# A change to a kernel

A Trainium2 kernel in Tile. Each change is traced through the code before it is run; then its result is given, and at the end why.

## The inputs

From the reference program:

~~~python
D_MODEL = 1024
BATCH = 1
SEQ = 2048
DEPTH = 2
CHUNK = 64
N_META = 16
Q_BLOCK = 128
HEAD_DIM = 64
SB_HEADS = 8
MLA_HEADS = 8
MLA_NOPE = 64
MLA_ROPE = 32
MLA_V = 64
MLA_Q_RANK = 256
MLA_KV_RANK = 256
ROPE_BASE = 10000.0
SWA_HEADS = 8
SWA_KV_HEADS = 2
WINDOW = 128
WINDOW_CHUNKS = WINDOW // CHUNK
BAND_BACK = WINDOW + CHUNK
FOX_HEADS = 8
FORGET_BIAS_INIT = 3.0
A_WIDTH = SB_HEADS * HEAD_DIM
B_WIDTH = MLA_HEADS * MLA_V
C_WIDTH = SWA_HEADS * HEAD_DIM
C_KV_WIDTH = SWA_KV_HEADS * HEAD_DIM
D_WIDTH = FOX_HEADS * HEAD_DIM
EVEN_WIDTH = A_WIDTH + B_WIDTH
ODD_WIDTH = C_WIDTH + D_WIDTH
EVEN_IN = 3 * A_WIDTH + MLA_Q_RANK + MLA_KV_RANK + MLA_ROPE + EVEN_WIDTH
ODD_IN = C_WIDTH + 2 * C_KV_WIDTH + 3 * D_WIDTH + FOX_HEADS + ODD_WIDTH
N_EVEN = (DEPTH + 1) // 2
N_ODD = DEPTH // 2
DN_ALPHA = (2 * DEPTH) ** 0.25
DN_BETA = (8 * DEPTH) ** -0.25
LN_EPS = 1e-5
RMS_EPS = 1e-6
NEG = -1e30
kernel_name = 'hybrid_chunk_causal_sb_mla_swa_fox'
def setup_inputs(seed: int = 0) -> dict:
    key = jax.random.key(seed)
    ks = jax.random.split(key, 15)
    nrm = lambda k, shape, scale: jax.random.normal(k, shape, jnp.float32) * scale
    return {
        'x': nrm(ks[0], (BATCH, SEQ, D_MODEL), 1.0),
        'meta_tokens': nrm(ks[1], (N_META, D_MODEL), 1.0),
        'w_in_even': nrm(ks[2], (N_EVEN, D_MODEL, EVEN_IN), D_MODEL ** -0.5),
        'g_cq': 1.0 + nrm(ks[3], (N_EVEN, MLA_Q_RANK), 0.02),
        'g_ckv': 1.0 + nrm(ks[4], (N_EVEN, MLA_KV_RANK), 0.02),
        'w_uq': nrm(ks[5], (N_EVEN, MLA_Q_RANK, MLA_HEADS * (MLA_NOPE + MLA_ROPE)), MLA_Q_RANK ** -0.5),
        'w_ukv': nrm(ks[6], (N_EVEN, MLA_KV_RANK, MLA_HEADS * (MLA_NOPE + MLA_V)), MLA_KV_RANK ** -0.5),
        'w_out_even': nrm(ks[7], (N_EVEN, EVEN_WIDTH, D_MODEL), DN_BETA * EVEN_WIDTH ** -0.5),
        'w_in_odd': nrm(ks[8], (N_ODD, D_MODEL, ODD_IN), D_MODEL ** -0.5),
        'b_forget': FORGET_BIAS_INIT + nrm(ks[9], (N_ODD, FOX_HEADS), 0.1),
        'sink_logits': nrm(ks[10], (N_ODD, SWA_HEADS), 0.5),
        'w_out_odd': nrm(ks[11], (N_ODD, ODD_WIDTH, D_MODEL), DN_BETA * ODD_WIDTH ** -0.5),
        'ln_gain': 1.0 + nrm(ks[12], (DEPTH, D_MODEL), 0.02),
        'ln_bias': nrm(ks[13], (DEPTH, D_MODEL), 0.02),
    }
def setup_inputs(seed=0):
    import zlib
    import numpy as np
    out = dict(_drawn_inputs(seed))
    spreads = {}
    factors = {'meta_tokens': 8.0,
     'g_cq': 8.0,
     'g_ckv': 8.0,
     'w_uq': 4.824,
     'w_ukv': 4.195,
     'b_forget': 64.0,
     'sink_logits': 24.509}
    for name, (base, spread) in spreads.items():
        noise = np.random.default_rng([zlib.crc32(name.encode()), seed]).standard_normal(out[name].shape)
        drawn = base * np.exp(spread * noise) if base else spread * noise
        out[name] = __import__('jax').numpy.asarray(drawn.astype(out[name].dtype))
    for name, factor in factors.items():
        out[name] = (out[name] * factor).astype(out[name].dtype)
    return out
~~~

## The kernel

This version passes the check below. Parts that the changes do not touch are left out, as marked.

~~~python
import heapq
from collections import deque
from contextlib import ExitStack
import numpy as np
import concourse.bass as bass
import concourse.tile as tile
from concourse import mybir
from concourse.bass_isa import ReduceOp
from concourse.masks import make_identity
F32 = mybir.dt.float32
F16 = mybir.dt.float16
BF16 = mybir.dt.bfloat16
# ... lines 13 to 17 left out
D = 1024
SEQ = 2048
META = 16
NT = SEQ + META
NTILE = SEQ // 128
NBLK = 4
# ... lines 24 to 28 left out
RMS_EPS = 1e-6
TINY = 2.0 ** -20
# ... lines 31 to 38 stand in the diff
def tile_block(u):
    return 0 if u == 16 else (NTILE - 1 - u) // 4
def tile_cols(u):
    return 128 * u, (META if u == 16 else 128)
class Pow2:
# ... lines 44 to 47 left out
    def col(self):
# ... lines 49 to 91 left out
    def at(self, lag, fn):
        self.n += 1
        heapq.heappush(self.ev, (self.t + lag, self.n, fn))
    def job(self, e, ns, fn, then=None, pr=None, lat=LAT):
        self.n += 1
        heapq.heappush(self.q[e], (self.t if pr is None else pr, self.n, ns, fn, then, lat))
        if e != "P":
            self.load[e] += ns
            self.kick(e)
# ... lines 101 to 105 left out
            def end():
                self.load[e] -= ns
                self.kick(e)
                if then is not None:
                    self.at(lat, then)
            self.at(ns, end)
    def tick(self, ns):
        end = self.t + ns
# ... lines 114 to 145 left out
    def get(self, fn, k=1):
# ... lines 147 to 158 left out
def act(n, ap=False, sb=False):
    return 0.834 * n + 50.0 + (93.0 if ap else 0.0) + (42.0 if sb else 0.0)
def dve(n):
    return 1.042 * n + 69.0
# ... lines 163 to 166 left out
def body(tc, io, stop=None):
# ... lines 168 to 170 left out
class Kern:
    def __init__(self, tc, io, ctx):
        self.tc, self.nc, self.io, self.ctx = tc, tc.nc, io, ctx
# ... lines 174 to 177 left out
        self.ps = ctx.enter_context(tc.tile_pool(name="ps", bufs=2, space=PSUM))
# ... lines 179 to 202 left out
    def pool(self, es, name, bufs=1, side="left"):
        return es.enter_context(self.tc.tile_pool(name=name, bufs=bufs, side=side, reuse_waits="tile"))
# ... lines 205 to 242 left out
        done = set()
# ... lines 244 to 278 left out
    def hold(self):
        b = self.blk
        b.n += 1
        return lambda: self.unhold(b)
# ... lines 283 to 296 left out
    def poll(self, cond, fn, every=300.0):
        if cond():
            fn()
        else:
            self.f.at(every, lambda: self.poll(cond, fn, every))
    def psP(self):
        return self.ps.tile([128, 512], F32, name="psP", tag="P", bufs=2)
    def psS(self):
        return self.ps.tile([128, 512], F32, name="psS", tag="S", bufs=4)
    def psO(self):
# ... lines 307 to 312 stand in the diff
        r = self.small.tile([128, 1], F32, name="amr", tag="amr")
        self.f.job("G", 400.0, lambda: self.nc.gpsimd.partition_all_reduce(r, m, 128, ReduceOp.absmax), lambda: then(r), pr)
    def absmax(self, out, src, axis, n, then, pr=None):
        self.f.job("D", dve(n), lambda: self.nc.vector.tensor_reduce(out, src, axis=axis, op=ALU.max, apply_absolute_value=True), then, pr)
    def split(self, src, s, hi, lo, n, then=None, pr=None):
# ... lines 318 to 320 left out
            lambda: f.job("D", dve(n), lambda: nc.vector.scalar_tensor_tensor(lo, src, s, hi, ALU.mult, ALU.subtract), then, pr), pr,
        )
    def prep(self, jobs):
        nc, f = self.nc, self.f
        def load(g):
            g.st = [self.wst.tile([128, 8, 128], F32, name="wst", tag="wst") for _ in g.src]
            left = [len(g.src)]
            def got():
                left[0] -= 1
                if not left[0]:
                    amax(g)
# ... lines 332 to 336 left out
            def fn():
                for j, st in enumerate(g.st):
                    nc.vector.tensor_reduce(mm[:, j:j + 1], st[:, :, :g.width], axis=AX.XY, op=ALU.max, apply_absolute_value=True)
                if k > 1:
                    nc.vector.tensor_reduce(mm[:, 0:1], mm[:, :k], axis=AX.X, op=ALU.max)
            f.job("D", k * dve(8 * g.width), fn, lambda: self.allreduce(mm[:, 0:1], lambda r: scale(g, r), f.t + LATE), f.t + LATE)
        def scale(g, r):
            def fn():
                g.s = self.p2.from_max(r)
# ... lines 346 to 349 left out
            def got():
                left[0] -= 1
                self.swst.free()
                if not left[0]:
                    g.ready = True
                    if g.norm:
                        self.maxnorm([w[0] for w in g.w], g)
# ... lines 357 to 365 left out
    def maxnorm(self, parts, g, after=None):
        nc, f = self.nc, self.f
        mx = self.small.tile([128, 24], F32, name="nmx", tag="nmx", bufs=3)
        left = [len(parts)]
# ... lines 370 to 380 left out
            def fn():
                for kt in range(k):
                    nc.tensor.matmul(ps[:, :n], lhsT=self.ones, rhs=sq[:, kt, :n], start=kt == 0, stop=kt == k - 1)
# ... lines 384 to 386 left out
            def end():
                self.sS.free()
                left[0] -= 1
                if not left[0]:
                    f.job("D", 100.0, lambda: nc.vector.tensor_reduce(mx[:, 23:24], mx[:, :len(parts)], axis=AX.X, op=ALU.max), root)
            f.job("D", dve(n), lambda: nc.vector.tensor_reduce(mx[:, i:i + 1], ps[:, :n], axis=AX.X, op=ALU.max), end)
# ... lines 393 to 395 left out
        def fin():
            def fn():
                g.nb = self.p2.mul(r, self.p2.inv(g.s), 1.02)
                g.nready = True
                if after:
                    after()
            f.job("D", 250.0, fn)
# ... lines 403 to 409 left out
    def halves(self, t):
        return [(0, 264), (264, 264)] if t == 0 else [(0, 512)]
# ... lines 412 to 414 left out
    def mm3(self, out, kts, st, mv, n, cut=6):
        nc = self.nc
        m, done = len(kts), 0
# ... lines 418 to 424 left out
    def proj_T(self, wt, kts, col, mv, t, emit, width=128):
        for o, n in self.halves(t):
            yield from self.bank()
            ps = self.psP()
            hold = self.hold()
            yield from self.mm3(
                ps[:width, :n], kts, lambda kt, x: wt[x][:, kt, col:col + width],
                lambda kt, x: mv(x)[:, kt, o:o + n], n,
            )
# ... lines 434 to 440 stand in the diff
        nc = self.nc
        c, r = tile_cols(u)
        o = c - blk_cols(tile_block(u))[0]
        yield from self.bank()
        ps = self.psP()
        hold = self.hold()
        total = sum(g[2] for g in groups)
        acc, k = 0.0, 0
        for kt in kts:
            for x, parts in ((0, (0, 1)), (1, (0,))):
                l = mv(x)[:, kt, o:o + r]
                for y in parts:
                    col = 0
# ... lines 454 to 466 left out
        def end():
# ... lines 468 to 527 stand in the diff
        src = ps[:r, 0:128].rearrange("p (a b) -> p a b", b=64)
        nc, s = self.nc, self.vscale
        hi = lambda: nc.scalar.activation(v[:r, :, 0, :], src, AF.Copy, scale=s)
        lo = lambda: nc.vector.scalar_tensor_tensor(v[:r, :, 1, :], src, s, v[:r, :, 0, :], ALU.mult, ALU.subtract)
        return v, hi, lo
    def v_evac(self, ps, u, pr, end):
        f = self.f
        v, hi, lo = self.v_tile(ps, u)
        pr.V[u] = v
        p = f.t - EARLY
        def fin():
            end()
            if u == 16:
                self.vm_tile(pr)
        f.job("A", act(128), hi, lambda: f.job("D", dve(128), lo, fin, p), p)
    def vm_tile(self, pr):
        nc, f = self.nc, self.f
        vm = self.vp.tile([128, 128], F16, name="vm", tag="vm", bufs=2)
        v = pr.V[16]
        def go():
# ... lines 548 to 554 stand in the diff
        e = self.sg.tile([128, 256], F32, name="ge", tag="sg")
        g = self.gp.tile([128, 128], F32, name="g", tag="g")
        src = ps[:r, col:col + 128]
        p = f.t - EARLY
        def fn():
            nc.vector.tensor_scalar(e[:r, :128], e[:r, :128], 1.0, 3e38, ALU.add, ALU.min)
            nc.vector.reciprocal(e[:r, :128], e[:r, :128])
            nc.vector.scalar_tensor_tensor(g[:r], src, fq[:r], e[:r, :128], ALU.mult, ALU.mult)
# ... lines 563 to 586 left out
    def qk(self, ps, hd, u, spans, Q, KV, mask=None):
# ... lines 588 to 592 left out
        for j, (kb, ko, w, o) in enumerate(spans):
# ... lines 594 to 607 left out
        end = c + w + (META if meta else 0)
# ... lines 609 to 617 left out
    def pv(self, it, pcol, hd, ch, first, last, done):
        e = Bag()
        e.it, e.pcol, e.hd, e.ch, e.first, e.last, e.done = it, pcol, hd, ch, first, last, done
        e.nt = ch[1] // 128
        e.meta = ch[2]
        e.hb = e.meta and hd == 1
        e.ready = False
        e.pr = self.f.t
        p = it.pack
        if p is None or p.hd != hd or p.nt + e.nt > 4:
            p = it.pack = Bag()
            p.it, p.hd, p.nt, p.es, p.t, p.asked, p.wait, p.pr = it, hd, 0, [], None, False, [], e.pr
# ... lines 630 to 636 left out
        p.left = len(p.es)
# ... lines 638 to 643 left out
        e.P, e.ready = P, True
# ... lines 645 to 648 left out
    def pv_go(self, e):
# ... lines 650 to 654 left out
        p.hb = p.es[-1].hb
# ... lines 656 to 668 left out
                self.shl.get(lambda: self.pv_tile(p, self.hl.tile([128, 1152], F16, name="hl", tag="hl")))
        go = lambda: self.pv_hi(e)
        if e.meta and it.hm == 0:
            it.hmq.append(lambda: self.pv_wait(p, go))
        else:
            self.pv_wait(p, go)
    def pv_wait(self, p, fn):
        if p.nb and p.t is None:
            p.wait.append(fn)
# ... lines 678 to 683 left out
        for fn in p.wait:
# ... lines 685 to 689 left out
        for fn in q:
# ... lines 691 to 698 left out
        def hi():
            if e.nt:
                nc.scalar.copy(t[:r, a:a + w], e.P[:r, e.pcol:e.pcol + w])
            if e.meta:
                nc.scalar.copy(mb[:, :, e.hd, :], src)
# ... lines 704 to 708 left out
            def fn():
                if e.nt:
                    eng.tensor_tensor(t[:r, a + w:a + 2 * w], e.P[:r, e.pcol:e.pcol + w], t[:r, a:a + w], ALU.subtract)
                if e.meta:
                    eng.tensor_tensor(mb[:, :, 2 + e.hd, :], src, mb[:, :, e.hd, :], ALU.subtract)
# ... lines 714 to 723 left out
    def pv_tr(self, p):
        r = p.it.r
        p.p = self.pt.tile([128, 9, 128], F16, name="pt", tag="pt")
# ... lines 727 to 730 left out
        def got():
            (self.shm if p.hb else self.shl).free()
            p.ready = True
            self.pump_mul()
        ns = DMAT if p.nb > 2 else 700.0
        self.f.job("S", ns, tr, got, p.pr, DLAT)
    def pump_mul(self):
        while self.mulq and self.mulq[0].ready:
            it = self.mulq[0].it
            if it.po is None:
# ... lines 741 to 743 left out
                        self.sO.get(self.got_o)
                    return
# ... lines 746 to 752 stand in the diff
        self.mulq[0].it.po = self.psO()
        self.pump_mul()
    def pv_mul(self, x):
        nc, it, p, r = self.nc, x.it, x.p, x.it.r
        for e in x.es:
            nt, hd = e.nt, e.hd
# ... lines 759 to 767 left out
    def pv_end(self, p):
        self.spt.free()
        if p.hb:
            p.it.mix()
    def new_item(self, pr, u):
        it = Bag()
        it.u, it.r, it.pr = u, tile_cols(u)[1], pr
# ... lines 775 to 778 left out
    def store_mixed(self, m, u, pair, done):
        nc, f = self.nc, self.f
        c, r = tile_cols(u)
# ... lines 782 to 788 stand in the diff
        while pr.fm is None or pr.VM is None:
# ... lines 790 to 793 left out
        def mix():
            m = self.mx.tile([128, 128], F32, name="mixed", tag="mixed")
            def fn():
                nc.vector.scalar_tensor_tensor(m[:r], it.po[:r], pr.fm[:r], pr.G[u][:r], ALU.mult, ALU.mult)
# ... lines 798 to 804 left out
        for hd in range(2):
# ... lines 806 to 823 left out
        r, pr = it.r, it.pr
# ... lines 825 to 837 left out
        both = [2]
# ... lines 839 to 845 left out
                f.job("D", dve(n), lambda: nc.vector.tensor_tensor(pc[:r, :n], ps[:r, :n], pc[:r, :n], ALU.mult), mulled, e.pr)
# ... lines 847 to 861 left out
        for hd in range(2):
# ... lines 863 to 908 left out
        sc, nsc = it.pr.sc, it.pr.nsc
        pr = es[0].pr
        st = self.small.tile([128, 8], F32, name="smt", tag="smt")
        def fn():
            m = mx[:r, 0:1]
            if nmx > 1:
                nc.vector.tensor_reduce(st[:r, 0:1], mx[:r, :nmx], axis=AX.X, op=ALU.max)
                m = st[:r, 0:1]
            nc.vector.tensor_scalar(st[:r, 1:2], m, nsc[:r], 10.0, ALU.mult, ALU.add)
# ... lines 918 to 928 left out
        def fn():
            for hd in range(2):
                sl = slice(64 * hd, 64 * hd + 64)
                nc.vector.scalar_tensor_tensor(m[:r, sl], it.po[:r, sl], it.rs[hd][:r], pr.G[u][:r, sl], ALU.mult, ALU.mult)
# ... lines 933 to 938 left out
    def ablock(self, tiles, item):
        def gen(n):
            left = [len(tiles)]
            def done():
# ... lines 943 to 945 left out
            for u in tiles:
                yield from item(u, done)
        return gen
    def need(self, kb, qb):
        def fn(m):
            if m >= 16:
                return -1
# ... lines 953 to 961 stand in the diff
        self.sg = P("sg", 2)
        self.kp = P("kp", kp)
        self.vp = P("vp", vp)
        self.qp = P("qp", qp)
        self.gp = P("gp", gp)
        self.shl, self.spt, self.shm = Slots(hl), Slots(pt), Slots(2)
    def load_x(self, es):
        nc, f, io = self.nc, self.f, self.io
        xp = self.pool(es, "xst", 1)
        st = [xp.tile([128, 8, blk_cols(t)[1]], F32, name=f"xst{t}") for t in range(NBLK)]
        mx = self.small.tile([128, 8], F32, name="xmx", tag="xmx", bufs=1)
# ... lines 973 to 975 left out
        left = [2 * NBLK]
# ... lines 977 to 981 left out
        def scale(r):
            def fn():
                self.sx = self.xn.s = self.p2.from_max(r)
            f.job("D", 250.0, fn, lambda: [spl(t) for t in range(NBLK)])
        def spl(t):
            k = [8]
            def got():
# ... lines 989 to 1002 left out
                def got(t=t, half=half):
                    self.absmax(mx[:, 2 * t + half:2 * t + half + 1], st[t][:, 4 * half:4 * half + 4, :], AX.XY, 2048, amaxed)
                nc.sync.dma_start(out=st[t][:, 4 * half:4 * half + 4, :], in_=io["xT"][:, 4 * half:4 * half + 4, c0:c0 + wd])
                f.at(XLOAD * (2 * t + half + 1) + 2000, got)
    def phase_sb(self):
        nc, io, f = self.nc, self.io, self.f
        es = ExitStack()
# ... lines 1010 to 1033 left out
        def units(pr):
            g = pr.g
            def fn():
                pr.ug = self.p2.mul(self.sx, g["g"].s, QS)
                pr.uv = self.p2.mul(self.sx, g["v"].s, QS)
                pr.ugm = self.p2.mul(self.sx, g["m"].s, QS)
                pr.isg = self.p2.inv(pr.ug, QS)
                pr.isgm = self.p2.inv(pr.ugm, QS)
                self.ugm[pr.i] = pr.ugm
            def fin():
                b = [self.p2.mul(self.xn.nb, g[n].nb) for n in "vgm"]
                self.um[pr.i], pr.fm = self.mix_units(b[0], b[1], pr.uv, pr.ug)
                self.bgm[pr.i] = b[2]
# ... lines 1047 to 1050 left out
            def fn():
                iqk = self.p2.inv(self.p2.mul(g["q"].s, g["k"].s))
                isx2 = self.p2.inv(self.p2.mul(self.sx, self.sx))
                pr.scp = self.p2.mul(iqk, isx2, 2.0 ** 50 * HD ** -0.5)
                pr.scn = self.p2.scal(pr.scp, -1.0)
            f.job("D", 500.0, fn, None, f.t - EARLY)
        def evac(pr, ps, u, end):
            c, r = tile_cols(u)
            p = f.t - EARLY
            v, hi, lo = self.v_tile(ps, u)
            sg = self.sg.tile([128, 256], F32, name="sg", tag="sg")
            g = self.gp.tile([128, 128], F32, name="g", tag="g")
            g2 = self.gp.tile([128, 128], F32, name="g2", tag="g2", bufs=3)
            pr.V[u] = v
            pr.G[u] = g
            def act_():
                hi()
                nc.scalar.activation(sg[:r, 0:128], ps[:r, 128:256], AF.Sigmoid, scale=pr.isg[:r])
                nc.scalar.activation(sg[:r, 128:256], ps[:r, 256:384], AF.Sigmoid, scale=pr.isgm[:r])
            def dve_():
                lo()
                nc.vector.scalar_tensor_tensor(g[:r], ps[:r, 128:256], QS, sg[:r, 0:128], ALU.mult, ALU.mult)
# ... lines 1073 to 1079 stand in the diff
        def pblock(p, t):
            pr = pairs[p]
            def gen():
# ... lines 1083 to 1090 left out
                for u in self.tiles_of(t):
                    yield from self.proj_tok(
                        [(g[n].w[0], 0, 128) for n in "vgm"], u, self.hmv(t), range(8),
                        lambda ps, end, u=u: evac(pr, ps, u, end),
                    )
                if t == 3:
                    self.prep([pairs[p + 1].g[n] for n in "mkq"] if p < 3 else [cqg[1], krg])
# ... lines 1098 to 1107 stand in the diff
            pr = pairs[p]
            for t in range(NBLK):
                A.append(self.ablock(self.tiles_of(t), lambda u, d, pr=pr: self.sb_item(pr, u, d)))
                P.append(pblock(p, t))
        P += [self.cq_block(t, cqg, krg) for t in range(NBLK)]
        self.mla_weights()
        self.drive(A, P, self.need(5, 2))
        f.flush()
        es.close()
    def mla_weights(self):
        self.gg = self.const.tile([128, 4], F32, name="gg")
        self.dma(self.gg, self.io["gl"])
        self.wq = [self.wm.tile([128, 2, 1024], F16, name=f"wuq{x}") for x in range(2)]
        self.wk = [self.wm.tile([128, 2, 1024], F16, name=f"wukv{x}") for x in range(2)]
# ... lines 1122 to 1124 left out
    def mla_prep(self):
        nc, io, f = self.nc, self.io, self.f
        def one(i, n, dst):
# ... lines 1128 to 1131 left out
            def got():
                left[0] -= 1
                if not left[0]:
                    f.job("D", 2 * dve(1024) + 1500, amax, lambda: self.allreduce(mm[:, 0:1], scale))
# ... lines 1136 to 1141 left out
                def fn():
                    g.s = self.p2.from_max(r)
# ... lines 1144 to 1147 left out
            def fin():
                self.swst.free()
                left[1] -= 1
                if not left[1]:
                    g.ready = True
# ... lines 1153 to 1161 left out
        self.fk = p2.mul(u, p2.inv(uk), 2.0 ** -24)
# ... lines 1163 to 1167 left out
        nc, io, f = self.nc, self.io, self.f
# ... lines 1169 to 1203 left out
                def got():
                    self.shl.free()
                    for x in range(2):
                        self.dma(io["cqT"][x][:, :, c:c + r], pt[:, 4 * x:4 * x + 4, :r])
                    self.dma(io["krT"][:, c:c + r], pt[:64, 8, :r], self.spt.free)
# ... lines 1209 to 1249 left out
    def phase_mla(self):
        nc, io, f = self.nc, self.io, self.f
        es = ExitStack()
        self.work_pools(es, "m", gp=2)
        self.rows = self.pool(es, "rowm", 3)
# ... lines 1255 to 1260 stand in the diff
        pairs = []
        for p in range(NPAIR):
            pr = Bag()
            pr.i = 4 + p
            pr.V, pr.G, pr.Q, pr.KV, pr.cum = {}, {}, {}, {}, None
            pr.VM = None
            pr.sc, pr.nsc = self.msc, self.mnsc
# ... lines 1268 to 1278 left out
        for p, pr in enumerate(pairs):
# ... lines 1280 to 1282 left out
        def load_cq(m):
            if m >= 16:
                return
            c0, wd = blk_cols(m % 4)
            cqt[m] = [cqp.tile([128, 4, 528], F16, name=f"cqt{x}", tag=f"cqt{x}") for x in range(2)]
            cqn[m] = 0
            def got():
                cqn[m] += 1
            for x in range(2):
                self.dma(cqt[m][x][:, :, :wd], io["cqT"][x][:, :, c0:c0 + wd], got)
        load_cq(0)
# ... lines 1294 to 1301 stand in the diff
            yield from self.until(lambda: len(tl) == 2)
            qr[t] = [qrp.tile([128, 528 if t == 0 else 512], F16, name=f"qr{x}{t}", tag=f"qr{x}{t}") for x in range(2)]
            left = [2 * len(self.halves(t))]
            hold = self.hold()
            def add():
                f.job("G", 1200.0, lambda: nc.gpsimd.tensor_tensor(rq[0][:, :wd], rq[0][:, :wd], rq[1][:, :wd], ALU.add),
                      lambda: f.job("A", act(wd, sb=True), lambda: nc.scalar.copy(qr[t][0][:, :wd], rq[0][:, :wd]), lo))
            def lo():
                f.job("D", dve(wd), lambda: nc.vector.tensor_tensor(qr[t][1][:, :wd], rq[0][:, :wd], qr[t][0][:, :wd], ALU.subtract),
                      lambda: [fin(), hold()])
            for x in range(2):
                def ev(ps, o, n, end, x=x):
                    def got():
                        end()
                        left[0] -= 1
                        if not left[0]:
                            add()
                    f.job("D", dve(n), lambda: nc.vector.scalar_tensor_tensor(
                        rq[x][:, o:o + n], ps[:, :n], 2.0 ** -24, tb[x][:, o:o + n], ALU.mult, ALU.mult), got, f.t - EARLY)
                yield from self.proj_T(self.wq, kts, 512 + 256 * x + 64 * p, lambda y: cq[y][:, 0:2, :], t, ev)
        def pblock(p, t):
            pr = pairs[p]
            c0, wd = blk_cols(t)
            def gen():
                m = 4 * p + t
                yield from self.until(lambda: cqn[m] == 2)
                cq = cqt[m]
                load_cq(m + 1)
                g = self.gp.tile([128, 4, 128], F32, name="gl4", tag="gl4")
                gm = self.gp.tile([16, 128], F32, name="glm", tag="glm", bufs=1) if t == 0 else None
                hold = self.hold()
                def scale():
                    f.job("G", gps(512), lambda: nc.gpsimd.tensor_scalar(g, g, pr.fg, None, ALU.mult), hold)
                    if gm is not None:
                        f.job("G", gps(128), lambda: nc.gpsimd.tensor_scalar(gm, gm, pr.fg[:16], None, ALU.mult))
                if t == 0:
                    self.dma(gm, io["gm"][p, SEQ:NT, :])
                    pr.G[16] = gm
                self.dma(g, io["gm"][p, c0:c0 + 512, :].rearrange("(a b) d -> b a d", b=128),
# ... lines 1341 to 1387 stand in the diff
                        [(self.wk, 512 + 128 * p, 128)], u, lambda y: cq[y][:, 2:4, :], kts,
# ... lines 1389 to 1391 left out
        A, P = [], []
# ... lines 1393 to 1402 left out
    def wo_absmax(self, layer):
        nc, io, f = self.nc, self.io, self.f
# ... lines 1405 to 1407 left out
        def one(kt):
            st = self.wst.tile([128, 8, 128], F32, name="wst", tag="wst").rearrange("p a b -> p (a b)")
            m = self.small.tile([128, 1], F32, name="amx", tag="amx")
            def scale(r):
                self.swst.free()
                def fn():
                    so[kt] = self.p2.from_max(r)
                    if len(so) == 8:
                        g.s = so
# ... lines 1417 to 1421 left out
        nc, io, f = self.nc, self.io, self.f
        g = self.wog
        sc = {}
        left = [8]
# ... lines 1426 to 1435 left out
            def got():
                self.swst.free()
                left[0] -= 1
                if not left[0]:
                    g.ready = True
# ... lines 1441 to 1446 left out
        nc, io, f = self.nc, self.io, self.f
        es = ExitStack()
# ... lines 1449 to 1454 left out
        self.blk = Bag()
        self.blk.n, self.blk.fn = 1, None
# ... lines 1457 to 1459 left out
            def got(x, r):
                rs[x] = r
                if len(rs) == 2:
                    f.job("D", 600.0, bounds)
# ... lines 1464 to 1479 left out
            def got():
                b.ready += 1
# ... lines 1482 to 1496 left out
                def fn():
                    nc.vector.scalar_tensor_tensor(xt[:r, sl], ps[:r], g.iU[:r], xt[:r, sl], ALU.mult, ALU.add)
                    nc.vector.bn_stats(st[:r, 6 * hf:6 * hf + 6], xt[:r, sl])
# ... lines 1500 to 1544 left out
        nc, io, f = self.nc, self.io, self.f
# ... lines 1546 to 1556 left out
        left = [5]
        def got(end):
            end()
            left[0] -= 1
            if not left[0]:
                f.job("A", 3 * act(NT) + 2600, logs, lambda: f.job("D", 8000.0, sums, self.srow.free))
# ... lines 1563 to 1565 left out
                f.job("D", dve(n), lambda: nc.vector.tensor_scalar(
                    z[:32, c0 + o:c0 + o + n], ps[:32, :n], box[0][:32], cs[:, 5:6], ALU.mult, ALU.add), lambda: got(end))
# ... lines 1568 to 1585 left out
    def phase_fox(self):
        nc, io, f = self.nc, self.io, self.f
        es = ExitStack()
# ... lines 1589 to 1607 left out
            def fn():
                ug = self.p2.mul(self.sh, g["g"].s, QS)
                uv = self.p2.mul(self.sh, g["v"].s, QS)
                pr.nisg = self.p2.scal(self.p2.inv(ug, QS), -1.0)
                b = [self.p2.mul(self.nh, g[n].nb) for n in "vg"]
                self.um[pr.i], fm = self.mix_units(b[0], b[1], uv, ug)
                pr.fq = self.p2.scal(fm, QS * E15)
# ... lines 1615 to 1617 left out
            def fn():
                pr.uqk = self.p2.mul(self.p2.mul(self.sh, g["q"].s, QS), self.p2.mul(self.sh, g["k"].s, QS), HD ** 0.5)
                pr.sc = self.p2.inv(pr.uqk)
                pr.nsc = self.p2.scal(pr.sc, -1.0)
# ... lines 1622 to 1632 left out
        def pblock(p, t):
            pr = pairs[p]
            def gen():
# ... lines 1636 to 1646 left out
                for u in self.tiles_of(t):
# ... lines 1648 to 1658 left out
                        pr.G[u] = self.gate_exp(ps, r, 128, pr.nisg, pr.fq, pr.G, half)
                    yield from self.proj_tok([(g[n].w[0], 0, 128) for n in ("vg" if u < 16 else "v")], u, self.hmv(t), range(8), ev)
# ... lines 1661 to 1672 stand in the diff
        A, P = [], []
        for p in range(NPAIR):
            pr = pairs[p]
            for t in range(NBLK):
                A.append(self.ablock(
                    self.tiles_of(t, False), lambda u, d, pr=pr: self.sm_item(pr, u, (self.mask["fox"], 128), d),
                ))
                P.append(pblock(p, t))
# ... lines 1681 to 1690 stand in the diff
        self.work_pools(es, "w", kp=4, vp=17, pt=3, gp=8)
        self.rows = self.pool(es, "roww", 5)
# ... lines 1693 to 1695 left out
        self.vscale = QS
        self.lobias = 0.0
        gk, gv = self.group(io["w1"][24]), self.group(io["w1"][25], norm=True)
        pairs = []
        KV, sh = {}, Bag()
# ... lines 1701 to 1714 left out
        def units(pr):
            p, g = pr.p, pr.g
            bias = [bp.tile([128, 512], F32, name=f"bias{hd}", tag=f"bias{hd}") for hd in range(2)]
            def fn():
# ... lines 1719 to 1727 left out
                heads = (p, 4 + p)
                pr.bias, pr.snk = bias, []
                for hd in range(2):
                    x = self.p2.scal(pr.uqk, 2.0 ** -(heads[hd] + 1))
                    nc.vector.scalar_tensor_tensor(bias[hd], tab[0], x, tab[1], ALU.mult, ALU.add)
                    pr.snk.append(self.p2.mul(sink[:, heads[hd]:heads[hd] + 1], pr.uqk))
            f.job("D", 2600.0, fn, lambda: self.poll(lambda: self.wog.s is not None, lambda: self.wo_split(1)) if p == 3 else None, f.t - EARLY)
        def pblock(p, t):
            pr = pairs[p]
            def gen():
# ... lines 1738 to 1745 stand in the diff
                if t == 0:
# ... lines 1747 to 1755 stand in the diff
                    yield from self.proj_tok([(g["g"].w[0], 0, 128)], u, self.hmv(t), range(8), ev)
            return gen
        A, P = [], []
        for p in range(NPAIR):
            pr = pairs[p]
            for t in range(NBLK):
# ... lines 1762 to 1766 left out
    def swa_item(self, pr, u, KV, sh, done):
# ... lines 1768 to 1770 left out
        nt = nw // 128
# ... lines 1772 to 1782 left out
        left = [2]
# ... lines 1784 to 1786 left out
            def sc():
                nc.vector.tensor_tensor_reduce(row[:, 0:nw], ps[:, 0:nw], pr.bias[hd][:, 0:nw], 1.0, -3e38, ALU.add, ALU.max, st[:, 0:1])
                mbias = pr.bias[hd][:, 256 + META * (15 - u):256 + META * (16 - u)]
                nc.vector.tensor_tensor_reduce(row[:, nw:n], ps[:, nw:n], mbias, 1.0, -3e38, ALU.add, ALU.max, st[:, 1:2])
                nc.vector.tensor_copy(row[:, n:n + 1], pr.snk[hd])
                nc.vector.tensor_copy(st[:, 2:3], pr.snk[hd])
                nc.vector.tensor_reduce(st[:, 3:4], st[:, 0:3], axis=AX.X, op=ALU.max)
                nc.vector.tensor_scalar(st[:, 4:5], st[:, 3:4], pr.nsc, 10.0, ALU.mult, ALU.add)
# ... lines 1795 to 1804 left out
            def hi():
                nc.scalar.copy(hl[:, o:o + nw], row[:, :nw])
                nc.scalar.copy(mb[:, :, hd, :], src)
            def lo():
                d, g = dve(nw + 60), gps(nw + 60)
                eng, name, ns = (nc.vector, "D", d) if f.load["D"] + d < f.load["G"] + g else (nc.gpsimd, "G", g)
                def fn():
                    eng.tensor_tensor(hl[:, o + nw:o + 2 * nw], row[:, :nw], hl[:, o:o + nw], ALU.subtract)
                    eng.tensor_tensor(mb[:, :, 2 + hd, :], src, mb[:, :, hd, :], ALU.subtract)
                f.job(name, ns, fn, after, pri)
# ... lines 1815 to 1822 left out
            p = self.pt.tile([128, 9, 128], F16, name="pt", tag="pt")
# ... lines 1824 to 1841 left out
        it.hl = self.hl.tile([128, 1152], F16, name="hl", tag="hl")
        for hd in range(2):
# ... lines 1844 to 1851 left out
def _host(inputs):
    f = lambda n: np.asarray(inputs[n], dtype=np.float32)
    x = np.concatenate([f("meta_tokens"), f("x")[0]], 0)[::-1]
    A = {"xr": x}
# ... lines 1856 to 1860 left out
    qa, ka, va, cq, ckv, kr, gate = np.split(w, np.cumsum([512, 512, 512, 256, 256, 32]), axis=1)
# ... lines 1862 to 1908 left out
    A["ropeq"] = np.stack([np.tile(cc.T, (4, 1)), np.tile(ss.T, (4, 1))])
    rk = np.zeros((2, 128, 17, 32), np.float32)
    for j, tb in enumerate((cc, ss)):
# ... lines 1912 to 1933 left out
def kernel(**inputs):
# ... lines 1935 to 1937 left out
    A = _host(inputs)
    io, arrays = {}, {}
    for n, a in A.items():
        arrays[f"in_{n}_dram"] = a
        io[n] = nc.dram_tensor(f"in_{n}_dram", a.shape, F32, kind="ExternalInput").ap()
    for n, (s, d) in _SCRATCH.items():
        io[n] = nc.dram_tensor(f"tmp_{n}_dram", s, d).ap()
    io["out"] = nc.dram_tensor("out_0_dram", (SEQ, D), F32, kind="ExternalOutput").ap()
# ... lines 1946 to 1949 left out
~~~

## The check

Each version is built for the chip and then run in the instruction-level simulator with its race detector on. The run must end, and the outputs must be finite and agree with the reference within bounds. A version can fail by a data race, a semaphore race, a deadlock, NaN or inf, wrong values, a read of memory that it has not written, or a refusal by the build. The simulator fills memory that was never written with NaN and refuses most reads of bytes that still belong to an earlier tile. Tile gives a tile its slot at its first write; tiles of one tag take their slots in the order in which the code first writes them, while other ready work may be reordered; a deadlock over slots is found when the kernel is built.

## Change 1, to the kernel above

~~~diff
--- before.py
+++ after.py
@@ -31,8 +31,8 @@
 BIG = 2.0 ** 100
 E15 = 2.0 ** 15
 QS = 2.0 ** -25
-LAT, DMA, DMAT, DLAT = 70.0, 560.0, 1180.0, 2000.0
-EARLY, LATE, XLOAD = 3000.0, 20000.0, 4000.0
+LAT, DMA, DMAT, DLAT = 70.0, 650.0, 1240.0, 1700.0
+EARLY, LATE, XLOAD, SLACK = 3000.0, 20000.0, 4000.0, 1500.0
 def blk_cols(t):
     c0 = SEQ - 512 * (t + 1)
     return c0, (528 if t == 0 else 512)
@@ -307,6 +307,8 @@
         return self.ps.tile([128, 128], F32, name="psO", tag="O", bufs=2)
     def dma(self, out, in_, then=None, lat=DLAT, pr=None, eng=None):
         self.f.job("S", DMA, lambda: self.nc.sync.dma_start(out=out, in_=in_), then, pr, lat)
+    def adma(self, out, in_, then=None, lat=DLAT, pr=None):
+        self.f.job("A", 180.0, lambda: self.nc.scalar.dma_start(out=out, in_=in_), then, pr, lat)
     def pdma(self, out, in_, then=None, lat=DLAT, pr=None):
         self.f.job("G", 1050.0, lambda: self.nc.gpsimd.dma_start(out=out, in_=in_), then, pr, lat)
     def allreduce(self, m, then, pr=None):
@@ -434,7 +436,8 @@
             def end(hold=hold):
                 self.sP.free()
                 hold()
-            self.f.at(LAT, lambda ps=ps, o=o, n=n, end=end: emit(ps, o, n, end))
+            blk = self.blk
+            self.f.at(LAT, lambda ps=ps, o=o, n=n, end=end: self.late(blk, lambda: emit(ps, o, n, end)))
     def hmv(self, t):
         return lambda x: self.hT[x][t]
     def proj_tok(self, groups, u, mv, kts, emit, cut=12):
@@ -468,60 +471,52 @@
             self.sP.free()
             hold()
         self.f.at(LAT, lambda: emit(ps, end))
-    def evac_hl(self, ps, hi, lo, scale, n, mid, end):
+    def heads(self, wt, kts, col, mv, t, scale, his, los, extra=()):
         nc, f = self.nc, self.f
-        pr = f.t - EARLY
-        def second():
-            mid()
-            f.job("D", dve(n), lambda: nc.vector.scalar_tensor_tensor(lo, ps, scale, hi, ALU.mult, ALU.subtract), end, pr)
-        f.job("A", act(n), lambda: nc.scalar.activation(hi, ps, AF.Copy, scale=scale), second, pr)
-    def hl_block(self, wt, kts, col, mv, t, X, Y, scale, hi, lo):
-        parts = self.halves(t)
-        left = [len(parts), len(parts)]
         def emit(ps, o, n, end):
-            def mid():
+            pr = f.t - EARLY
+            left = [2]
+            hold = self.hold()
+            def both():
                 left[0] -= 1
                 if not left[0]:
-                    hi()
-            def fin():
-                left[1] -= 1
-                if not left[1]:
-                    lo()
-                end()
-            self.evac_hl(ps[:, :n], X[:, o:o + n], Y[:, o:o + n], scale, n, mid, fin)
+                    end()
+            def hi():
+                for x in range(2):
+                    nc.scalar.activation(his[x][:, o:o + n], ps[64 * x:64 * x + 64, :n], AF.Copy, scale=scale)
+            def lo():
+                for x in range(2):
+                    nc.vector.scalar_tensor_tensor(
+                        los[x][:, o:o + n], ps[64 * x:64 * x + 64, :n], scale, his[x][:, o:o + n], ALU.mult, ALU.subtract
+                    )
+            def copies():
+                for d, s in extra:
+                    nc.vector.tensor_copy(d[:, o:o + n], s[:, o:o + n])
+            ap = not isinstance(scale, float)
+            def second():
+                f.job("D", 2 * dve(n), lo, end, pr)
+                if extra:
+                    f.job("D", len(extra) * (0.4 * n + 69.0), copies, hold, pr)
+                else:
+                    hold()
+            f.job("A", 2 * act(n, ap), hi, second, pr)
         yield from self.proj_T(wt, kts, col, mv, t, emit)
-    def copies(self, lst, pr=None, then=None):
-        left = [len(lst)]
-        hold = self.hold()
-        def got():
-            left[0] -= 1
-            if not left[0]:
-                hold()
-                if then:
-                    then()
-        return lambda: [self.dma(o, i, got, pr=self.f.t - EARLY) for o, i in lst]
-    def q_block(self, wt, kts, col, mv, t, out, scale=QS):
-        _, wd = blk_cols(t)
-        X = self.xy.tile([128, 528], F16, name="qx", tag="X")
-        Y = self.xy.tile([128, 528], F16, name="qy", tag="Y")
+    def late(self, blk, fn):
+        b, self.blk = self.blk, blk
+        fn()
+        self.blk = b
+    def q_block(self, wt, kts, col, mv, t, scale=QS):
         qa = self.qp.tile([128, 528], F16, name="qa", tag="qa")
         qb = self.qp.tile([128, 528], F16, name="qb", tag="qb")
-        out += [qa, qb, X, Y]
-        hi = self.copies([(qa[0:64, :wd], X[0:64, :wd]), (qb[64:128, :wd], X[64:128, :wd])])
-        lo = self.copies([(qa[64:128, :wd], Y[0:64, :wd]), (qb[0:64, :wd], Y[64:128, :wd])])
-        yield from self.hl_block(wt, kts, col, mv, t, X, Y, scale, hi, lo)
-    def k_block(self, wt, kts, col, mv, t, out, scale=QS):
-        _, wd = blk_cols(t)
-        X = self.xy.tile([128, 528], F16, name="kx", tag="X")
-        kl = self.kp.tile([128, 528], F16, name="kl", tag="kl")
-        ka = self.kp.tile([128, 528], F16, name="ka", tag="ka")
-        kb = self.kp.tile([128, 528], F16, name="kb", tag="kb")
-        out += [ka, kb, kl]
-        hi = self.copies([
-            (ka[0:64, :wd], X[0:64, :wd]), (ka[64:128, :wd], X[0:64, :wd]),
-            (kb[0:64, :wd], X[64:128, :wd]), (kb[64:128, :wd], X[64:128, :wd]),
-        ])
-        yield from self.hl_block(wt, kts, col, mv, t, X, kl, scale, hi, lambda: None)
+        yield from self.heads(wt, kts, col, mv, t, scale, (qa[0:64], qb[64:128]), (qa[64:128], qb[0:64]))
+        self.q = (qa, qb)
+    def k_block(self, wt, kts, col, mv, t, scale=QS):
+        ka, kb, kl = [self.kp.tile([128, 528], F16, name=n, tag=n) for n in ("ka", "kb", "kl")]
+        yield from self.heads(
+            wt, kts, col, mv, t, scale, (ka[0:64], kb[64:128]), (kl[0:64], kl[64:128]),
+            ((ka[64:128], ka[0:64]), (kb[0:64], kb[64:128])),
+        )
+        self.k = (ka, kb, kl)
     def v_tile(self, ps, u):
         r = tile_cols(u)[1]
         v = self.vp.tile([128, 2, 2, 64], F16, name="vt", tag="vt")
@@ -548,7 +543,7 @@
             pr.VM = vm
             for j in range(8):
                 hd, part = j % 2, j // 4
-                self.dma(vm[16 * j:16 * j + 16, 64 * hd:64 * hd + 64], v[:META, hd, part, :], pr=f.t - EARLY)
+                self.adma(vm[16 * j:16 * j + 16, 64 * hd:64 * hd + 64], v[:META, hd, part, :], pr=f.t - EARLY)
         f.job("G", 200.0, lambda: nc.gpsimd.memset(vm, 0.0), go, f.t - EARLY)
     def gate_exp(self, ps, r, col, isg, fq, out, end, first=None):
         nc, f = self.nc, self.f
@@ -746,7 +741,7 @@
                 self.sO.take()
                 it.po = self.psO()
             p = self.mulq.popleft()
-            self.f.job("P", 87.0 * p.nt + (56.0 if p.hb else 0.0), lambda p=p: self.pv_mul(p), lambda p=p: self.pv_end(p), p.pr)
+            self.f.job("P", 104.0 * p.nt + (56.0 if p.hb else 0.0), lambda p=p: self.pv_mul(p), lambda p=p: self.pv_end(p), p.pr)
     omul = False
     def got_o(self):
         self.omul = False
@@ -782,7 +777,7 @@
         t = self.mx.tile([128, 2, 128], F16, name="mxd", tag="mxd")
         def lo():
             f.job("G", gps(128), lambda: nc.gpsimd.tensor_tensor(t[:r, 1, :], m[:r], t[:r, 0, :], ALU.subtract),
-                  lambda: self.dma(self.io["mx"][c:c + r, pair], t[:r], done))
+                  lambda: f.at(SLACK, lambda: self.dma(self.io["mx"][c:c + r, pair], t[:r], done)))
         f.job("A", act(128, sb=True), lambda: nc.scalar.copy(t[:r, 0, :], m[:r]), lo)
     def sb_item(self, pr, u, done):
         nc, f = self.nc, self.f
@@ -953,9 +948,8 @@
             k = 4 * ((m - kb) // 4) + 3 if m >= kb else -1
             return max(k, m - qb)
         return fn
-    def work_pools(self, es, tag, hl=3, pt=4, kp=5, vp=22, qp=2, gp=9, xy=2):
+    def work_pools(self, es, tag, hl=3, pt=4, kp=5, vp=22, qp=2, gp=9):
         P = lambda n, b: self.pool(es, n + tag, b)
-        self.xy = P("xy", xy)
         self.hl = P("hl", hl)
         self.pt = P("pt", pt)
         self.mx = P("mx", 3)
@@ -1073,7 +1067,7 @@
                 nc.vector.scalar_tensor_tensor(g2[:r], ps[:r, 256:384], QS, sg[:r, 128:256], ALU.mult, ALU.mult)
             def fin():
                 end()
-                self.dma(io["gm"][pr.i, c:c + r, :], g2[:r], pr=p)
+                f.at(SLACK, lambda: self.dma(io["gm"][pr.i, c:c + r, :], g2[:r], pr=p))
                 if u == 16:
                     self.vm_tile(pr)
             f.job("A", 3 * act(128) + 186, act_, lambda: f.job("D", 3 * dve(128), dve_, fin, p), p)
@@ -1098,10 +1092,9 @@
                 yield from self.until(lambda: g["k"].ready and g["q"].ready)
                 if t == 0:
                     qk_units(pr)
-                pr.KV[t], q = [], []
-                yield from self.k_block(g["k"].w[0], range(8), 0, self.hmv(t), t, pr.KV[t])
-                yield from self.q_block(g["q"].w[0], range(8), 0, self.hmv(t), t, q)
-                pr.Q[t] = (q[0], q[1])
+                yield from self.k_block(g["k"].w[0], range(8), 0, self.hmv(t), t)
+                yield from self.q_block(g["q"].w[0], range(8), 0, self.hmv(t), t)
+                pr.KV[t], pr.Q[t] = self.k, self.q
             return gen
         A, P = [], []
         for p in range(NPAIR):
@@ -1255,6 +1248,18 @@
         self.srow = Slots(3)
         cqp = self.pool(es, "cqp", 2)
         qrp = self.pool(es, "qrp", 1)
+        rp = self.pool(es, "rope", 1)
+        k2p = self.pool(es, "k2p", 1)
+        k2, kr3 = {}, {}
+        for t in range(NBLK):
+            c0, wd = blk_cols(t)
+            kr3[t] = k2p.tile([128, wd], F16, name=f"kr3{t}")
+            for r0 in (0, 64):
+                self.dma(kr3[t][r0:r0 + 32, :], io["krT"][32:64, c0:c0 + wd])
+            for y in range(2 if t == 0 else 1):
+                a, b = k2[t, y] = [k2p.tile([128, wd], F16, name=f"k2{n}{t}{y}") for n in "ab"]
+                for dst in (a[64:96], a[96:128], b[0:32], b[32:64]):
+                    self.dma(dst, io["krT"][0:32, c0:c0 + wd])
         self.lobias = 0.0
         self.vscale = 2.0 ** -23
         kts = range(2)
@@ -1294,8 +1299,8 @@
         qr = {}
         def rope(p, t, cq, fin):
             c0, wd = blk_cols(t)
-            tb = [self.xy.tile([128, 528], F32, name=f"ropeq{x}", tag=f"ropeq{x}", bufs=1) for x in range(2)]
-            rq = [self.xy.tile([128, 528], F32, name=f"rq{x}", tag=f"rq{x}", bufs=1) for x in range(2)]
+            tb = [rp.tile([128, 528], F32, name=f"ropeq{x}", tag=f"ropeq{x}") for x in range(2)]
+            rq = [rp.tile([128, 528], F32, name=f"rq{x}", tag=f"rq{x}") for x in range(2)]
             tl = []
             for x in range(2):
                 self.dma(tb[x][:, :wd], io["ropeq"][x][:, c0:c0 + wd], lambda: tl.append(1))
@@ -1341,47 +1346,30 @@
                          lambda: self.poll(lambda: pr.fgready, scale))
                 for i in range(4):
                     pr.G[15 - 4 * t - i] = g[:, 3 - i, :]
-                X = self.xy.tile([128, 528], F16, name="kx", tag="X")
-                Y = self.xy.tile([128, 528], F16, name="ky", tag="Y")
-                ka, kb, k2a, k2b, kr3 = [
-                    self.kp.tile([128, 528], F16, name=n, tag=n) for n in ("ka", "kb", "k2a", "k2b", "kr3")
-                ]
-                khi = self.copies([
-                    (ka[0:64, :wd], X[0:64, :wd]), (ka[64:128, :wd], X[0:64, :wd]),
-                    (kb[0:64, :wd], X[64:128, :wd]), (kb[64:128, :wd], X[64:128, :wd]),
-                ])
-                klo = self.copies([(k2a[0:64, :wd], Y[0:64, :wd]), (k2b[64:128, :wd], Y[64:128, :wd])])
-                self.copies(
-                    [(dst[r0:r0 + 32, :wd], io["krT"][0:32, c0:c0 + wd]) for dst, r0 in ((k2a, 64), (k2a, 96), (k2b, 0), (k2b, 32))]
-                    + [(kr3[r0:r0 + 32, :wd], io["krT"][32:64, c0:c0 + wd]) for r0 in (0, 64)]
-                )()
-                yield from self.hl_block(self.wk, kts, 128 * p, lambda y: cq[y][:, 2:4, :], t, X, Y, self.fk, khi, klo)
-                pr.KV[t] = (ka, kb, None, k2a, k2b, kr3)
-                q2a = self.qp.tile([128, 528], F16, name="q2a", tag="q2a")
-                q2b = self.qp.tile([128, 528], F16, name="q2b", tag="q2b")
+                ka, kb = [self.kp.tile([128, 528], F16, name=n, tag=n) for n in ("ka", "kb")]
+                k2a, k2b = k2[(t, p % 2) if t == 0 else (t, 0)]
+                yield from self.heads(
+                    self.wk, kts, 128 * p, lambda y: cq[y][:, 2:4, :], t, self.fk,
+                    (ka[0:64], kb[64:128]), (k2a[0:64], k2b[64:128]), ((ka[64:128], ka[0:64]), (kb[0:64], kb[64:128])),
+                )
+                pr.KV[t] = (ka, kb, None, k2a, k2b, kr3[t])
+                qa, qb, q2a, q2b = [self.qp.tile([128, 528], F16, name=n, tag=n) for n in ("qa", "qb", "q2a", "q2b")]
                 hold2 = self.hold()
                 def q2r():
                     r0 = 64 * (p % 2)
-                    lst = []
-                    for x in range(2):
-                        lst.append((q2a[64 + 32 * x:96 + 32 * x, :wd], qr[t][x][r0:r0 + 32, :wd]))
-                        lst.append((q2b[32 * x:32 + 32 * x, :wd], qr[t][x][r0 + 32:r0 + 64, :wd]))
-                    self.copies(lst, then=None)()
-                    hold2()
+                    def fn():
+                        for x in range(2):
+                            nc.vector.tensor_copy(q2a[64 + 32 * x:96 + 32 * x, :wd], qr[t][x][r0:r0 + 32, :wd])
+                            nc.vector.tensor_copy(q2b[32 * x:32 + 32 * x, :wd], qr[t][x][r0 + 32:r0 + 64, :wd])
+                    f.job("D", 1100.0, fn, hold2)
                 if p % 2 == 0:
                     yield from rope(p, t, cq, q2r)
                 else:
                     q2r()
-                X2 = self.xy.tile([128, 528], F16, name="qx", tag="X")
-                Y2 = self.xy.tile([128, 528], F16, name="qy", tag="Y")
-                qa = self.qp.tile([128, 528], F16, name="qa", tag="qa")
-                qb = self.qp.tile([128, 528], F16, name="qb", tag="qb")
-                hi = self.copies([
-                    (qa[0:64, :wd], X2[0:64, :wd]), (qb[64:128, :wd], X2[64:128, :wd]),
-                    (q2a[0:64, :wd], X2[0:64, :wd]), (q2b[64:128, :wd], X2[64:128, :wd]),
-                ])
-                lo = self.copies([(qa[64:128, :wd], Y2[0:64, :wd]), (qb[0:64, :wd], Y2[64:128, :wd])])
-                yield from self.hl_block(self.wq, kts, 128 * p, lambda y: cq[y][:, 0:2, :], t, X2, Y2, 2.0 ** -24, hi, lo)
+                yield from self.heads(
+                    self.wq, kts, 128 * p, lambda y: cq[y][:, 0:2, :], t, 2.0 ** -24,
+                    (qa[0:64], qb[64:128]), (qa[64:128], qb[0:64]), ((q2a[0:64], qa[0:64]), (q2b[64:128], qb[64:128])),
+                )
                 pr.Q[t] = ((qa, q2a), (qb, q2b))
                 for u in self.tiles_of(t):
                     yield from self.proj_tok(
@@ -1661,12 +1649,11 @@
                 yield from self.until(lambda: g["k"].ready and g["q"].ready)
                 if t == 0:
                     qk_units(pr)
-                pr.KV[t], q = [], []
                 hold = self.hold()
                 self.poll(lambda: self.cumready, lambda b=self.blk: self.late(b, lambda: [cums(pr, p, t), hold()]))
-                yield from self.k_block(g["k"].w[0], range(8), 0, self.hmv(t), t, pr.KV[t])
-                yield from self.q_block(g["q"].w[0], range(8), 0, self.hmv(t), t, q)
-                pr.Q[t] = (q[0], q[1])
+                yield from self.k_block(g["k"].w[0], range(8), 0, self.hmv(t), t)
+                yield from self.q_block(g["q"].w[0], range(8), 0, self.hmv(t), t)
+                pr.KV[t], pr.Q[t] = self.k, self.q
                 if t == 3 and p < 3:
                     self.prep([pairs[p + 1].g[n] for n in "kq"])
             return gen
@@ -1681,10 +1668,6 @@
         self.drive(A, P, self.need(5, 2))
         f.flush()
         es.close()
-    def late(self, blk, fn):
-        b, self.blk = self.blk, blk
-        fn()
-        self.blk = b
     def phase_swa(self):
         nc, io, f = self.nc, self.io, self.f
         es = ExitStack()
@@ -1738,8 +1721,8 @@
                 g = pr.g
                 if p == 0:
                     yield from self.until(lambda: gk.ready and gv.nready)
-                    KV[t] = []
-                    yield from self.k_block(gk.w[0], range(8), 0, self.hmv(t), t, KV[t])
+                    yield from self.k_block(gk.w[0], range(8), 0, self.hmv(t), t)
+                    KV[t] = self.k
                     for u in self.tiles_of(t):
                         yield from self.proj_tok([(gv.w[0], 0, 128)], u, self.hmv(t), range(8), lambda ps, end, u=u: self.v_evac(ps, u, sh, end))
                 yield from self.until(lambda: g["g"].nready and g["q"].ready and len(tl) == 3)
@@ -1747,9 +1730,8 @@
                     units(pr)
                 if t == 1 and p < 3:
                     self.prep([pairs[p + 1].g[n] for n in "gq"])
-                q = []
-                yield from self.q_block(g["q"].w[0], range(8), 0, self.hmv(t), t, q)
-                pr.Q[t] = (q[0], q[1])
+                yield from self.q_block(g["q"].w[0], range(8), 0, self.hmv(t), t)
+                pr.Q[t] = self.q
                 for u in self.tiles_of(t, False):
                     def ev(ps, end, u=u):
                         pr.G[u] = self.gate_exp(ps, 128, 0, pr.nisg, pr.fq, pr.G, end)
~~~

### Trace

**1. Hunks in order.**
- Constants: DMA, DMAT and DLAT change; `SLACK` is new.
- `adma`: issues a DMA from the scalar queue.
- `proj_T`: the emit goes through `self.late(blk, ...)`.
- `evac_hl`, `hl_block` and `copies` go. `heads` evacuates PSUM in two 64-partition halves straight into the Q/K tiles, with `tensor_copy` duplicates.
- `q_block`, `k_block`: tags qa, qb, ka, kb, kl; results in `self.q` and `self.k`.
- `vm_tile`: eight DMAs move to `adma`.
- `pv_mul` cost; `SLACK` before the mx and gm stores.
- `work_pools`: pool `xy` is removed.
- MLA: new pools `rope` and `k2p`; `k2` and `kr3` are persistent; the K, Q and rope-row writes change.
- SB, FOX and SWA callers adopt the new names; `late` moves within the class.

**2. Constants, costs, SLACK.** The numbers feed the emission model. The stores still name `t[:r]` and `g2[:r]` after their producing instructions. Does a later emission let `g2` be reused first? `g2` has bufs=3, and its next writer could precede the delayed store only if three more evacuations are emitted in the 1500 ns plus queue time. Each evacuation needs a 12-pass, eight-kt projection, and act_ alone costs 3*act(128)+186, about 660 ns. The whole projection of 384 columns is far longer than that. The store names its own tile object in any case. No fault is shown.

**3. `adma`.** `nc.scalar.dma_start` is HWDGE with an F16 source and an F16 destination, so there is no cast. `vm[16*j:16*j+16, ...]` is memset before `go`. Tile supplies the waits for the memset and the v writes. Closed.

**4. `late`.** It swaps `self.blk`, runs the emit and restores it. `hold` inside `heads` thus counts on the block that was current at projection. `self.late` is now defined beside `heads` and is still a method. Closed.

**5. Layout of Q and K.** Old: ka = head 0 hi in both halves; kb = head 1 hi in both; kl = lo of head 0, then head 1. New: `his` is ka[0:64], kb[64:128]; the extras fill ka[64:128] and kb[0:64]; `los` is kl[0:64], kl[64:128]. Same bytes.
Old qa = [hi0; lo0] and qb = [lo1; hi1]. New `los` is qa[64:128], qb[0:64]. Same bytes. In both halves (264+264 for t=0) the slice is `o:o+n` on ends 264 and 528, which fit the 528-wide tiles.

**6. Operand legality with a float scale.** In SB, FOX and SWA `scale=QS` is a float. `scalar_tensor_tensor(los[x], ps[64x:...], scale, his[x])` then has one PSUM input and one SBUF input. Only one input comes from SBUF, so no SBUF start partitions differ. Outputs start at 0 or 64. The duplicates have one SBUF input each, and the shift from 0 to 64 is an output start only. Closed for these three phases.

**7. Persistent k2 in MLA.** Does pair p+1 overwrite `k2` before pair p's queries have read it? Blocks t=1..3 have one copy, t=0 has two chosen by `p % 2`. With `need(5, 2)`, m=5 gives k = 4*0+3 = 3, so block (1, t=1) would wait for A block 3, pair 0's last. m=4 gives k=-1 and may run early, but it writes copy 1. m=8 gives k=3, and copy 0's readers in pair 0 are finished. The MLA drive call is left out, so this is the pattern only if it uses the same bound; kp is the default 5 there. The rope rows k2a[64:128] and k2b[0:64] are loaded once, and `heads` writes only the other halves.

**8. First write before read of kr3 and k2.** 4*2 + 5*4 = 28 DMAs are queued before `load_cq(0)`, and block 0 awaits `cqn[m] == 2`. The heap orders equal priorities by n, so those writes are emitted first. Tile adds the data waits. Rows 0:32 and 64:96 of kr3 are written; the `qk` lines that read it are left out, and the old block wrote the same rows.

**9. Space.** Removed: X and Y, 2*2*1056 = 4224 B; k2a, k2b, kr3 in kp, 15*1056 = 15840 B. Added: kr3 4128 B, k2 at t=0 4224 B, the rest 6144 B, together 14496 B. The rope tiles keep the same 8448 B. Use falls.

**10. q2r.** `tensor_copy(q2a[64+32x:96+32x], qr[t][x][r0:r0+32])` has one SBUF input per instruction and starts on quadrants. With r0+32 up to 96 and +64 up to 128, bounds hold. `qr` is F16, as is q2a. The hi halves q2a[0:64] and q2b[64:128] come from qa[0:64] and qb[64:128]. Closed.

**11. `heads` in MLA with `self.fk`.** `self.fk = p2.mul(u, p2.inv(uk), 2.0 ** -24)` is a computed per-partition column, not a float; the new code's `ap = not isinstance(scale, float)` allows for that case. Before, `evac_hl` used all 128 partitions: `ps[:, :n]`, hi `X[:, ...]` and the column all started at partition 0.
Now, for x=1, the DVE instruction is `scalar_tensor_tensor(k2b[64:128], ps[64:128, :n], self.fk, kb[64:128], ...)`. `scale` is passed unsliced, so the pointer scalar starts at partition 0 while SBUF input in1 starts at 64. Is that allowed? By the Trainium skill's VectorE page (two Vector instructions with no wait between them), the back end compares the start partitions of the SBUF inputs of `scalar_tensor_tensor`, pointer scalar included, and refuses the instruction with NCC_IBIR297 when they differ. The stated exemption is a pointer scalar in PSUM. `Pow2.col` is left out, but these columns serve `gpsimd.tensor_scalar(g, g, pr.fg, ...)`, and GpSimd cannot read PSUM, so they are in SBUF.

**12. Shape of the same operand.** The column covers 128 partitions while out, ps and in1 cover 64, for x=0 too and in the ScalarE activation. Other uses cut it to match: `pr.isg[:r]`, `nsc[:r]`, `box[0][:32]`, `pr.fg[:16]`. A shape check may catch this as well, even before step 11's refusal. Whether the builder has one is not shown. If nothing refused it, the values would probably be right, since the power-of-two factor appears to be common to all partitions.

**13. Weighing.** The layouts, k2 reuse pattern, space and waits hold on the printed lines. The fault is static: every MLA K block emits the x=1 instruction with SBUF starts 0 and 64, whatever the schedule. It is met at build, before any run. The remaining doubt is whether this check's build applies that rule or a partition-count rule. The forecast is a refusal by the build at the `self.fk` operand of `heads`.

Verdict before the run: the build refuses it (chance of passing: 24 in 100).

### Result

The version was refused by the build.

~~~text
AssertionError: activation scale partition size mismatch: AP[0] has 128 partitions, AP[1] has 64 partitions
  line 502, in emit: f.job("A", 2 * act(n, ap), hi, second, pr)
  line 100, in job: self.kick(e)
  line 105, in kick: fn()
  line 486, in hi: nc.scalar.activation(his[x][:, o:o + n], ps[64 * x:64 * x + 64, :n], AF.Copy, scale=scale)
~~~

## Trying a fix

Step 12 found this fault: the shared `scale` column is AP[0] with 128 partitions, while the PSUM half `ps[64 * x:64 * x + 64, :n]` is AP[1] with 64. The ScalarE line is met before step 11's DVE instruction. Both need the column cut to rows 64 * x to 64 * x + 64; a float must stay whole.

~~~diff
--- before.py
+++ after.py
@@ -473,4 +473,5 @@
         self.f.at(LAT, lambda: emit(ps, end))
     def heads(self, wt, kts, col, mv, t, scale, his, los, extra=()):
+        sc = [scale if isinstance(scale, float) else scale[64 * x:64 * x + 64] for x in range(2)]
         nc, f = self.nc, self.f
         def emit(ps, o, n, end):
@@ -484,9 +485,9 @@
             def hi():
                 for x in range(2):
-                    nc.scalar.activation(his[x][:, o:o + n], ps[64 * x:64 * x + 64, :n], AF.Copy, scale=scale)
+                    nc.scalar.activation(his[x][:, o:o + n], ps[64 * x:64 * x + 64, :n], AF.Copy, scale=sc[x])
             def lo():
                 for x in range(2):
                     nc.vector.scalar_tensor_tensor(
-                        los[x][:, o:o + n], ps[64 * x:64 * x + 64, :n], scale, his[x][:, o:o + n], ALU.mult, ALU.subtract
+                        los[x][:, o:o + n], ps[64 * x:64 * x + 64, :n], sc[x], his[x][:, o:o + n], ALU.mult, ALU.subtract
                     )
             def copies():
~~~

Each half now has a 64-partition scale. For x=1 the column and `kb[64:128]` both start at partition 64, so the DVE start rule holds too; the factor is the same number in every row and floats pass unchanged. The build goes on into the rest of MLA, FOX and SWA, where persistent `k2` reuse under the left-out drive call, or a slot deadlock, could still show. The printed block bound and the space total favour a pass. Chance of passing: 77 in 100.

The patched version passed the check.

The pass confirms that the cut column satisfies the build and that nothing else in the check fails; the version was not run on a chip. For the check the patch cures the fault, and it gives up nothing: no order is added and float scales stay whole. Both cuts were tested together, so the run does not prove the vector one alone. That the factor is equal in every row rests on left-out lines. No other printed call of `heads` passes a column.

## Why change 1 failed

The deciding rule, that an activation's scale must cover as many partitions as its input, comes from the build's message; the activation scales `pr.isg[:r]` and `pr.isgm[:r]` follow it. Before the change, `evac_hl` was called with `ps[:, :n]` and `X[:, o:o + n]`, all 128 partitions, so the whole column matched. The callers that pass a float, such as `QS`, have no column to cut.

On a chip. The build refuses this version, so no program exists and nothing reaches a chip.

The trace in hindsight. The forecast of a refusal at the `self.fk` operand was right. Step 12 holds the reported cause, at x=0 and in the activation too. Step 11 found the same unsliced operand but led with the x=1 vector instruction and NCC_IBIR297; the build stopped before that instruction, so step 13's "every MLA K block emits the x=1 instruction" did not come about. Step 2 is false in "a 12-pass, eight-kt projection": the printed loops of `proj_tok` form three products for each of the eight kt, and 12 is only the default of its `cut` argument; no verdict rests on it. The result settles step 12's doubt whether a shape check exists. Step 11's start-partition refusal was never seen; the patched version lacks that mismatch, since `sc[1]` starts at 64. Steps 7 and 8 rested partly on the left-out MLA drive call and `qk` lines; the patched version's pass supports them.

To carry over. When a full-height instruction is split into partition halves, check that every per-partition scale or scalar column is cut to the same rows, and test the helper with each caller's scale, since a float caller hides the omission.
